# A change to a kernel

A Trainium2 kernel in Tile. Each change is traced through the code before it is run; then its result is given, and at the end why.

## The inputs

From the reference program:

~~~python
D_MODEL = 1024
BATCH = 1
SEQ = 256
DEPTH = 2
N_A_LAYERS = DEPTH // 2
N_B_LAYERS = DEPTH - N_A_LAYERS
D_SSM = D_MODEL
SSM_GROUP = 16
N_GROUPS = D_SSM // SSM_GROUP
STATE = 64
N_HEADS = 16
HEAD_DIM = 64
D_ATT = N_HEADS * HEAD_DIM
D_FF = 2816
CONV_W = 3
Q_BLOCK = 128
EPS = 1e-6
DT_MIN = 1e-3
DT_MAX = 1e-1
N_HEADS_A = 16
N_KV_A = 4
HEAD_DIM_A = 64
WINDOW = 128
N_HEADS_B = 8
KEY_DIM_B = 128
VAL_DIM_B = 128
CONV_K = 4
CHUNK = 64
NUM_BUCKETS = 32
MAX_DISTANCE = 128
DN_ALPHA = (2 * DEPTH) ** 0.25
DN_BETA = (8 * DEPTH) ** -0.25
LN_EPS = 1e-5
NORM_EPS = 1e-6
NEG_INF = -1e30
Q_A = N_HEADS_A * HEAD_DIM_A
KV_W = N_KV_A * HEAD_DIM_A
QK_B = N_HEADS_B * KEY_DIM_B
V_B = N_HEADS_B * VAL_DIM_B
CONV_CH = 2 * QK_B + V_B
SPLIT_SIZES = (Q_A, KV_W, KV_W, CONV_CH, N_HEADS_B, N_HEADS_B, V_B, 2 * D_MODEL)
N_IN = sum(SPLIT_SIZES)
SPLIT_POINTS = tuple(int(s) for s in np.cumsum(SPLIT_SIZES)[:-1])
_drawn_inputs = setup_inputs
def setup_inputs(seed=0):
    out = dict(first_inputs(seed))
    for name, value in second_inputs(seed + 1).items():
        if name != "x":
            out[name + "_2"] = value
    return out
def setup_inputs(seed=0):
    import zlib
    import numpy as np
    out = dict(_drawn_inputs(seed))
    spreads = {}
    factors = {'norm_mix': 5.139,
     'norm_ffn': 2.668,
     'norm_kv': 5.112,
     'norm_final': 2.723,
     'ssm_a_re': 8.0,
     'ssm_b_re': 3.231,
     'ssm_b_im': 3.204,
     'ssm_c_re': 3.255,
     'ssm_c_im': 3.207,
     'ffn_conv_b': 7.917,
     'dn_norm_g_2': 6.942,
     'sinks_2': 8.0,
     'rel_bias_2': 3.131}
    for name, (base, spread) in spreads.items():
        noise = np.random.default_rng([zlib.crc32(name.encode()), seed]).standard_normal(out[name].shape)
        drawn = base * np.exp(spread * noise) if base else spread * noise
        out[name] = __import__('jax').numpy.asarray(drawn.astype(out[name].dtype))
    for name, factor in factors.items():
        out[name] = (out[name] * factor).astype(out[name].dtype)
    return out
~~~

## The kernel

This version passes the check below. Parts that the changes do not touch are left out, as marked.

~~~python
from contextlib import ExitStack
import numpy as np
import concourse.bass as bass
import concourse.tile as tile
from concourse import mybir
from concourse._compat import with_exitstack
F32 = mybir.dt.float32
F32R = mybir.dt.float32r
AF = mybir.ActivationFunctionType
ALU = mybir.AluOpType
PSUM = bass.MemoryType.PSUM
P = 128
T = 256
D = 1024
KD = D // P
# ... lines 16 to 23 left out
    def matmul(self, out, lhsT, rhs, start, stop):
        n = int(np.prod(out.shape[1:]))
        self.now += max(n, T) / 2400 if rhs.dtype == F32R else max(n, 64) / 600
        self.pe.matmul(out, lhsT=lhsT, rhs=rhs, start=start, stop=stop)
# ... lines 28 to 30 left out
class Lane:
    def __init__(self, c, todo):
        self.c, self.todo, self.ready, self.want = c, list(todo), 0.0, None
    def free(self):
        return self.want is None or self.want in self.c.done
# ... lines 36 to 42 left out
def weave(c, tasks, fill, drain=False):
    pe, lanes, fill, want = c.pe, [Lane(c, t) for t in tasks], list(fill), None
    while True:
# ... lines 46 to 53 left out
        elif fill and (want is None or want in c.done):
# ... lines 55 to 61 left out
class Core:
    def __init__(self, ctx, tc, I, O):
        self.tc, self.nc, self.I, self.O = tc, tc.nc, I, O
        self.drams = 0
        self.const = self.pool(ctx, "const", 1)
        self.hp = [self.pool(ctx, "h0", 1)]
        self.tiny = self.pool(ctx, "tiny", 8)
        self.psum = self.pool(ctx, "psum", 8, space=PSUM)
        nc = self.nc
        self.pe, self.done, self.tails, self.aside = Tensor(nc.tensor), set(), [], iter(())
        self.early, self.norm = None, []
        self.ident = self.const.tile([P, P], F32, name="ident")
        nc.sync.dma_start(out=self.ident, in_=I["ident"])
        self.mhalf = self.const.tile([P, 1], F32, name="mhalf")
        nc.vector.memset(self.mhalf, -0.5)
    def dram(self, *sh):
        self.drams += 1
        return self.tc.dram_tile(list(sh), F32, name=f"scratch{self.drams}")
# ... lines 80 to 82 left out
    def pool(self, ctx, name, bufs, **kw):
        return ctx.enter_context(self.tc.tile_pool(name=name, bufs=bufs, **kw))
    def ps(self, *shape):
        b = self.psum.tile([P, 512], F32, name="ps")
        if not shape:
            return b
        n = int(np.prod(shape))
        names = "abc"[:len(shape)]
        return b[:, :n].rearrange(f"p ({' '.join(names)}) -> p {' '.join(names)}", **dict(zip(names, shape)))
    def weight_pools(self, ctx, raw, parts):
        self.raw, self.wp = self.pool(ctx, "raw", raw), self.pool(ctx, "wp", parts)
    def hold_pools(self, ctx, parts, raw=0):
        self.hold_raw = self.pool(ctx, "hraw", raw) if raw else self.raw
        self.hold = self.pool(ctx, "hold", parts)
    def norm_pools(self, ctx):
        self.nrm = self.pool(ctx, "nrm", 2)
        self.gain = self.pool(ctx, "gain", 2)
    def split(self, h, l, src, share=0):
        o = [self.nc.scalar.copy(out=h, in_=src).ins]
        n = src.shape[-1] - share
        for e, c in ((self.nc.vector, slice(0, n)), (self.nc.gpsimd, slice(n, None))):
            if c.start != src.shape[-1] and c.stop != 0:
                r = e.tensor_tensor(out=l[..., c], in0=src[..., c], in1=h.bitcast(F32)[..., c], op=ALU.subtract)
                o.append(r.ins)
        return o
    def unit(self, src, share=0, hold=False):
        raw = (self.hold_raw if hold else self.raw).tile([P, 1024], F32, name="raw")
        self.nc.sync.dma_start(out=raw, in_=src)
        pool = self.hold if hold else self.wp
        h = pool.tile([P, 1024], F32R, name="wh")
        l = pool.tile([P, 1024], F32R, name="wl")
        with self.behind_norm():
            self.split(h, l, raw, share)
        return h, l
    def behind_norm(self):
        order = ExitStack()
        for ins in self.norm:
# ... lines 120 to 126 left out
    def cols(self, out, w, x):
        for k in range(KD):
            a = slice(k * P, (k + 1) * P)
            self.mm3(out, (w[0][:, a], w[1][:, a]), (x[0][:, k, :], x[1][:, k, :]), k == 0, k == KD - 1)
    def rows(self, acc, w, t, g, start, stop, halves=(0, 1)):
        s = slice(t * P, (t + 1) * P)
        for n in halves:
            a = slice(n * 512, n * 512 + 512)
            self.mm3(acc[2 * t + n], (g[0][:, s], g[1][:, s]), (w[0][:, a], w[1][:, a]), start, stop)
    def cols_steps(self, out, w, x):
        for k in range(KD):
            a = slice(k * P, (k + 1) * P)
# ... lines 139 to 141 left out
    def toks(self, out, ws, x, t):
        s = slice(t * P, (t + 1) * P)
        for k in range(KD):
            a = slice((k % 4) * T, (k % 4) * T + T)
# ... lines 146 to 166 left out
        self.early = load
# ... lines 168 to 172 left out
    def act(self, **kw):
        return self.nc.scalar.activation(**kw)
# ... lines 175 to 184 left out
    def row_gemm(self, units, g, tail, hold=None, wait=lambda j: None, apart=True, share=0):
        n, held, acc, hold = units.shape[0], [], None, hold or HOLD
# ... lines 187 to 213 left out
    def rstd(self, ms, eps, scale=1.0):
# ... lines 215 to 224 left out
    def flip(self, hT, xn, t, halves=(0, 1)):
# ... lines 226 to 251 left out
    def ln(self, t, acc, scale, g, b):
        nc, x = self.nc, self.x
        stt = nc.vector.scalar_tensor_tensor
        st = self.tiny.tile([P, 2, 6], F32, name="st")
        pre = self.nrm.tile([P, D], F32, name="xn")
        halves = [slice(i * 512, (i + 1) * 512) for i in range(2)]
        for i, s in enumerate(halves):
            stt(out=pre[:, s], in0=acc[i], scalar=scale, in1=x[:, t, s], op0=ALU.mult, op1=ALU.add)
            nc.vector.bn_stats(out=st[:, i, :], in_=pre[:, s])
        mv = self.tiny.tile([P, 2], F32, name="mv")
        nc.vector.bn_aggr(out=mv, in_=st)
        r = self.rstd(mv[:, 1:2], LN_EPS)
        for s in halves:
            stt(out=pre[:, s], in0=pre[:, s], scalar=mv[:, 0:1], in1=g[:, s], op0=ALU.subtract, op1=ALU.mult)
        for s in halves:
            self.norm = [stt(out=x[:, t, s], in0=pre[:, s], scalar=r, in1=b[:, s], op0=ALU.mult, op1=ALU.add).ins]
# ... lines 268 to 279 left out
    def conv_gate(self, cw, cb):
        nc = self.nc
        def gate(pool, ps, m):
            g = ps[:, 0, :]
            a = pool.tile([P, T], F32, name="cv")
            nc.scalar.activation(out=a, in_=g, func=AF.Copy, scale=cw[:, 2, m:m + 1])
# ... lines 286 to 290 left out
            return s
        return gate
    def ffn(self, x, state, up, down, gate, tail, after):
        nc = self.nc
        with ExitStack() as ctx:
            self.hold_pools(ctx, HOLD)
            act, once = self.pool(ctx, "act", 4), self.pool(ctx, "once", 1)
            gp = self.pool(ctx, "gp", LAG + 2)
            acc, held, gts = [self.ps() for _ in range(4)], [], {}
            self.done.discard("first")
            def gated(m, ps):
                s = gate(act, ps, m)
# ... lines 303 to 306 left out
            def first():
                yield from self.behind(state, x)
                for c in range(2):
                    u = once.tile([P, 2, T], F32, name=f"u{c}")
                    nc.scalar.copy(out=u, in_=state[c][0])
                    state[c] = u
                self.done.add("first")
            def turn():
# ... lines 315 to 343 left out
            weave(self, [[turn()]], [first(), main()] + after, drain=True)
# ... lines 345 to 348 left out
HOLD = 6
MH, MR = 5, 2
TS = 8
NC = T // TS
NG, GC, NP = 64, 16, 64
SL = 3
# ... lines 355 to 370 left out
PI_B = float(np.float32(TWO_PI - PI_A))
PI_C = float(TWO_PI - PI_A - np.float32(TWO_PI - PI_A))
ROUND = 12582912.0
def ssm(c, yT, after):
    nc, I = c.nc, c.I
    V, S, G, PE = nc.vector, nc.scalar, nc.gpsimd, c.pe
    def tt(o, a, b, op, e=V):
        e.tensor_tensor(out=o, in0=a, in1=b, op=op)
        return o
    def stt(o, a, s, b, op0, op1):
        V.scalar_tensor_tensor(out=o, in0=a, scalar=s, in1=b, op0=op0, op1=op1)
        return o
    def ts(o, a, s1, s2, op0, op1=None):
        V.tensor_scalar(out=o, in0=a, scalar1=s1, scalar2=s2, op0=op0, **({} if op1 is None else dict(op1=op1)))
        return o
    def load(pool, name, *sh, src=None, e=nc.sync):
        t = pool.tile([P, *sh], F32, name=name)
        e.dma_start(out=t, in_=I[name] if src is None else src)
        return t
    with ExitStack() as ctx:
        one = c.pool(ctx, "s1", 1)
        W = one.tile([P, 2, TS + 1, NG], F32, name="W")
        Z = one.tile([P, 2, TS, NG], F32, name="Z")
        Er = one.tile([P, NG, NC], F32, name="Er")
        Es = one.tile([P, NG, NC], F32, name="Es")
        r8 = one.tile([P, NG], F32, name="r8")
        sg = one.tile([P, 1], F32, name="sg")
# ... lines 398 to 405 left out
        rows = [one.tile([P, 8 * P], F32, name=f"rows{i}") for i in range(2)]
        def row(i, n, part=NC):
            r = slice(i % 4 * 32, i % 4 * 32 + part)
            return rows[i // 4][r].rearrange("p (a b) -> p a b", b=n), c.ident[r, r]
        turn = one.tile([P, 2], F32, name="turn")
        turn_h, turn_l = (one.tile([P, NG], F32, name=n) for n in ("turnh", "turnl"))
        with ExitStack() as prep:
            c.norm_pools(prep)
            c.x = c.pool(prep, "x0", 1).tile([P, 2, D], F32, name="x")
# ... lines 415 to 422 left out
            S.dma_start(out=ldt, in_=I["ssm_log_dt"])
            ar, ai = load(sm, "ssm_ar", NG, e=S), load(sm, "ssm_ai", NG, e=S)
            for t in range(2):
                for i in range(2):
                    s = slice(i * 512, i * 512 + 512)
# ... lines 428 to 436 left out
            on = sm.tile([NG, P], F32, name="on")
# ... lines 438 to 576 left out
        def group(kt):
# ... lines 578 to 593 left out
            gt, ca = out
# ... lines 595 to 601 left out
            kr, _ = row(kt % SL, P, GC)
# ... lines 603 to 648 left out
            for hf in range(2):
                hs = slice(hf * 4, hf * 4 + 4)
                py = c.ps(4, P)
                for g in range(4):
                    gi = hf * 4 + g
                    PE.matmul(py[:NC, g, :], lhsT=U[:, kt, gi, :], rhs=m[:, gi, :], start=True, stop=False)
                    PE.matmul(py[:NC, g, :], lhsT=sx[:, gi, :], rhs=ca[:, gi, 1:, :], start=False, stop=True)
                S.copy(out=ys[:, :, hs, :].rearrange("c t g h -> c g t h"),
                       in_=py[:NC].rearrange("c g (t h) -> c g t h", t=TS))
# ... lines 658 to 662 left out
            stt(pre, uT[:, kt, :].rearrange("p (c t) -> p c t", t=TS), dsk[:, kt:kt + 1],
                pz.rearrange("p t c -> p c t"), ALU.mult, ALU.add)
            y = pre.rearrange("p c t -> p (c t)")
            S.activation(out=y, in_=y, func=AF.Gelu_apprx_tanh)
# ... lines 667 to 671 left out
class Glu:
# ... lines 673 to 677 left out
    def ahead(self):
        for _ in range(3 * (KD - 2)):
            yield next(self.gate_product)
    def gate(self, t, acc):
        for i in range(2):
            self.c.act(out=self.th[:, t, i * 512:i * 512 + 512], in_=acc[i], func=AF.Tanh, scale=0.5)
        yield 0
    def run(self, tail, after):
        c = self.c
        stt = c.nc.vector.scalar_tensor_tensor
        with ExitStack() as ctx:
            c.hold_pools(ctx, 4, 2)
            self.th = th = c.pool(ctx, "glu", 1).tile([P, 2, D], F32, name="th")
            def prod(t, acc):
                def update(i, s):
                    stt(out=th[:, t, s], in0=th[:, t, s], scalar=1.0, in1=acc[i], op0=ALU.add, op1=ALU.mult)
                    stt(out=c.x[:, t, s], in0=th[:, t, s], scalar=0.5, in1=c.x[:, t, s], op0=ALU.mult, op1=ALU.add)
                return tail(t, update)
            early, c.early = c.early, None
            def later():
                c.early = early
# ... lines 699 to 701 left out
def stick_breaking(c, hk, state, place_q, g_q, oT, after):
    nc, I = c.nc, c.I
    V, S, PE = nc.vector, nc.scalar, c.pe
    c.done = {"in0", "in1"}
    B = P + 1
    with ExitStack() as ctx:
        one = c.pool(ctx, "a1", 1)
        wk = c.pool(ctx, "a2", LANES)
        c.hold_pools(ctx, 4)
        kT = one.tile([P, KD, T], F32, name="kT")
        v = one.tile([P, 2, D], F32, name="v")
        qs = {}
        before = one.tile([P, P], F32, name="before")
        nc.sync.dma_start(out=before, in_=I["before"])
        begin = one.tile([P, 3 * B], F32, name="begin")
        V.memset(begin, 0.0)
# ... lines 718 to 724 left out
        def keys(m):
# ... lines 726 to 728 left out
            S.copy(out=kT[:, m, :], in_=pk)
        def turn():
            norm = c.norm
# ... lines 732 to 735 left out
            c.norm = norm
            yield 0
        def query(m):
# ... lines 739 to 742 left out
            S.activation(out=qs[m], in_=pq, func=AF.Copy, scale=0.125)
            c.done.add(f"k{m}")
        def value(n, p):
            S.activation(out=v[:, :, n * T:n * T + T], in_=p, func=AF.Copy, scale=0.5)
# ... lines 747 to 755 left out
        po, left = {}, {m: 2 for m in range(KD)}
        def head(i):
# ... lines 758 to 783 left out
            S.copy(out=wt, in_=pt)
            yield f"v{m // 2}"
            yield HOP
            if m not in po:
                po[m] = c.ps(T)
            PE.matmul(po[m][r, :P], lhsT=v[:, 0, f], rhs=wt[:, 0], start=True, stop=True)
            PE.matmul(po[m][r, P:], lhsT=v[:, 0, f], rhs=wt[:, 1], start=True, stop=False)
            PE.matmul(po[m][r, P:], lhsT=v[:, 1, f], rhs=wt[:, 2], start=False, stop=True)
            left[m] -= 1
            if left[m] == 0:
                c.split(oT[0][:, m, :], oT[1][:, m, :], po[m])
                c.done.add(f"o{m}")
        pair = lambda m: (keys(m), query(m))
        fill = [first(), keys(0), turn(), keys(1), query(0), query(1), *pair(2), *pair(3), *pair(4), *pair(5),
                *pair(6), *pair(7), values(2), values(3)]
        weave(c, [[head(i) for i in range(n, 16, LANES)] for n in range(LANES)], fill + after, drain=True)
CH = 64
NH = 8
NHH = NH // 2
# ... lines 803 to 805 left out
WR, WP = 3, 5
HM = 2.8
HM2 = 2.0
MAN = 1
QQ = (2, 2)
ORD = 2
VF = 14.0
KEEP = 0
# ... lines 814 to 820 stand in the diff
SH_QA = 0
SH_G = SH_B = SH_Z = 640
SH_S = 0
HOP = 2.4
def hybrid(c, i, hT, state, place):
    nc, I = c.nc, c.I
    V, S, G, PE = nc.vector, nc.scalar, nc.gpsimd, c.pe
    QW, QI = (nc.gpsimd, nc.scalar, nc.sync)[QQ[0]], (nc.gpsimd, nc.scalar, nc.sync)[QQ[1]]
    W = lambda n: I["w_in_2_" + n][i]
    tt = lambda o, a, b, op, e=V: e.tensor_tensor(out=o, in0=a, in1=b, op=op)
    stt = lambda o, a, s, b, op0, op1, e=V: e.scalar_tensor_tensor(out=o, in0=a, scalar=s, in1=b, op0=op0, op1=op1)
# ... lines 832 to 834 left out
    hop = lambda n=1: n * (HM2 if late else HM)
    with ExitStack() as ctx:
        one = c.pool(ctx, "m1", 1)
        small = c.pool(ctx, "mu", 4)
        pools = {n: c.pool(ctx, "m" + n, b) for n, b in (("k2", K2), ("k1", K1), ("keep1", KE1), ("keep2", KE2))}
        def tile_(kind, *sh, part=P):
            n = int(np.prod(sh))
            names = "abcd"[:len(sh)]
            t = pools[kind].tile([P, 512 if kind[-1] == "2" else 256], F32, name=kind)[:part, :n]
            return t.rearrange(f"p ({' '.join(names)}) -> p {' '.join(names)}", **dict(zip(names, sh)))
        k2 = lambda *sh, part=P: tile_("k2", *sh, part=part)
        k1 = lambda *sh, part=P: tile_("k1", *sh, part=part)
        keep2 = lambda *sh: tile_("keep2", *sh)
        keep1 = lambda *sh: tile_("keep1", *sh)
        col = lambda n, *sh, part=P: one.tile([part, *sh], F32, name=n)
        dtb = col("dtb", 1)
        nc.sync.dma_start(out=dtb, in_=I["dt_bias_2"][i])
        alog = col("alog", 2, part=NHH)
        nc.sync.dma_start(out=alog, in_=I["a_log_2"][i])
        cw = col("cw", 4, 24)
        nc.sync.dma_start(out=cw, in_=I["conv_w_2"][i])
        sel, cut, msk, lev, bd = c.mixer_consts
        sink = col("sink", 16)
        nc.sync.dma_start(out=sink, in_=I["sinks_2"][i].partition_broadcast(P))
        dng = col("dng", P)
        nc.sync.dma_start(out=dng, in_=I["dn_norm_g_2"][i].partition_broadcast(P))
        V.tensor_scalar(out=dng, in0=dng, scalar1=0.5, scalar2=None, op0=ALU.mult)
        beta = col("beta", T)
        sp, l1 = ([col(f"{n}{h}", T, part=NHH) for h in range(2)] for n in ("sp", "l1"))
        bcol = col("bcol", 2, 2, NHH)
        yaT = c.pair(place)
        full = [col(f"full{n}", 2, P) for n in range(LH)]
# ... lines 867 to 873 stand in the diff
            pb = c.ps(T)
            yield from c.cols_steps(pb, w, hx)
            for f in range(2):
                r = slice(64 * f, 64 * f + NHH)
                c.act(out=beta[r], in_=pb[r], func=AF.Tanh, scale=0.5)
                V.tensor_scalar(out=beta[r], in0=beta[r], scalar1=0.5, scalar2=0.5, op0=ALU.mult, op1=ALU.add)
                r = slice(64 * f + 32, 64 * f + 32 + NHH)
                S.activation(out=sp[f], in_=pb[r], func=AF.Identity, bias=dtb[r])
                S.activation(out=l1[f], in_=sp[f], func=AF.Abs)
                c.act(out=l1[f], in_=l1[f], func=AF.Exp, scale=-1.0)
                G.tensor_scalar(out=l1[f], in0=l1[f], scalar1=1.0, scalar2=1.0, op0=ALU.mult, op1=ALU.add)
        def beta_cols():
            for f in range(2):
                r, pt = slice(64 * f, 64 * f + NHH), c.ps(2, NHH)
# ... lines 888 to 890 left out
        def conv(f, n, m):
# ... lines 892 to 895 left out
            a = k1(T)
            S.activation(out=a, in_=p, func=AF.Copy, scale=cw[:, 3, src:src + 1])
            for d in (1, 2, 3):
                stt(a[:, d:], p[:, :T - d], cw[:, 3 - d, src:src + 1], a[:, d:], ALU.mult, ALU.add)
            h = k1(T)
            c.act(out=h, in_=a, func=AF.Tanh, scale=0.5)
            if n == 2:
                stt(h, h, 1.0, a, ALU.add, ALU.mult)
                return h
            if n == 1:
                kq[m] = keep2(2, T)
            stt(kq[m][:, 1 - n], h, 1.0, a, ALU.add, ALU.mult)
# ... lines 908 to 979 left out
        def window(j):
# ... lines 981 to 992 left out
            for e, h in enumerate(heads):
# ... lines 994 to 998 left out
                for b, a in cuts:
                    V.tensor_tensor_reduce(out=p[:, a], in0=s[:, a], in1=p[:, a], op0=ALU.add, op1=ALU.max,
                                           scale=1.0, scalar=sink[:, h:h + 1], accum_out=mx[:, e, b:b + 1])
# ... lines 1002 to 1027 left out
            tt(ot, o, sm.rearrange("p e b -> p b e")[:, :, :, None].to_broadcast([P, 2, 2, CH]), ALU.mult)
            yield hop()
# ... lines 1030 to 1036 left out
        def prep(f):
            yield f"kq{f}"
            pss = c.ps(2, T)
            sq = []
            for h in range(NHH):
                sq.append(k2(2, T))
                S.activation(out=sq[h], in_=kq[f * NHH + h], func=AF.Square)
            yield hop()
            for h in range(NHH):
                PE.matmul(pss[:NHH], lhsT=sel[:, h, :], rhs=sq[h], start=h == 0, stop=h == NHH - 1)
                yield 0.4
            lr = k2(2, T, part=NHH)
# ... lines 1049 to 1052 left out
            g = k1(T, part=NHH)
            stt(g, sp[f], 0.0, l1[f], ALU.max, ALU.add)
            V.tensor_scalar(out=g, in0=g, scalar1=alog[:, f:f + 1], scalar2=-1.0, op0=ALU.mult, op1=ALU.mult)
            gc = k1(T, part=NHH)
            V.tensor_tensor_scan(out=gc, data0=cut, data1=g, initial=0.0, op0=ALU.mult, op1=ALU.add)
            ra, rb = k2(2, T, part=NHH), k2(2, T, part=NHH)
# ... lines 1059 to 1081 stand in the diff
            cols = col(f"cols{f}", 3, 2, NHH)
            pt = c.ps(3, 2, NHH)
            for n, r in enumerate((ra[:, 0], rb[:, 0], rb[:, 1])):
                for t in range(2):
                    PE.transpose(pt[:, n, t, :], r[:, t * P:(t + 1) * P], c.ident[:NHH, :NHH])
            V.tensor_copy(out=cols, in_=pt)
            kf[f] = col(f"kf{f}", 2, 2, NHH)
            c.act(out=kf[f], in_=cols[:, 1:3], func=AF.Exp)
            tt(kf[f][:, 0], kf[f][:, 0], bcol[:, f], ALU.mult)
            lc = col(f"lc{f}", NHH, 2, 16)
            for h in range(NHH):
                m = f * NHH + h
                a = kq[m]
# ... lines 1095 to 1119 stand in the diff
            G.dma_start(out=d_l.rearrange("t b i j -> (b i) t j"), in_=lc.rearrange("p h t j -> p (h t) j"))
            ni = 16 * NHH
            li = col("li", 16, 16, part=ni)
            G.dma_start(out=li, in_=d_l.rearrange("t b i j -> (t b) i j"))
            ti = k2(2, 16, 16, part=ni)
            QI.dma_start(out=ti[:, 0], in_=I["eye16"])
            for j in range(15):
                n, w = 15 - j, j + 1
                u = small.tile([ni, 64], F32, name="u")[:, :n * w].rearrange("p (a b) -> p a b", b=w)
                tt(u, li[:, j + 1:, j:j + 1].to_broadcast([ni, n, w]), ti[:, 0, j:j + 1, :w].to_broadcast([ni, n, w]),
                   ALU.mult, G)
                tt(ti[:, 0, j + 1:, :w], ti[:, 0, j + 1:, :w], u, ALU.subtract, G)
            G.tensor_scalar(out=ti[:, 1].rearrange("p a b -> p b a"), in0=ti[:, 0], scalar1=1.0, scalar2=0.0,
                            op0=ALU.mult, op1=ALU.add)
            G.dma_start(out=d_t.rearrange("s t b i j -> (t b) s i j"), in_=ti)
            T16[f] = col(f"T16{f}", 2 * NHH, 2, 16)
            for s in range(2):
                G.dma_start(out=T16[f][:, :, s], in_=d_t[s].rearrange("t b i j -> (b i) t j"))
            yield PREP
            c.done.add(f"prep{f}")
        def head(f, h):
            yield f"prep{f}"
            m = f * NHH + h
            if m < LH:
                yield m * STAG
            a, la = kq[m], LA[m]
            D = k1(2, 2, CH)
            o = tt(D.rearrange("p t s (b j) -> p (t s) b j", j=16),
                   T16[f][:, 2 * h:2 * h + 2].rearrange("p t s j -> p (t s) j")[:, :, None].to_broadcast([P, 4, 4, 16]),
                   bd[:, None].to_broadcast([P, 4, 4, 16]), ALU.mult)
# ... lines 1150 to 1156 stand in the diff
                    PE.transpose(pt[:, t, :], a[:, 0, t * P:(t + 1) * P], c.ident)
                kt = k2(2, 2, P)
                for n in range(2):
                    if KTD and n == 0:
                        tt(kt[:, n], pt, kf[f][:, n, :, h, None].to_broadcast([P, 2, P]), ALU.mult)
                        continue
                    for t in range(2):
                        S.activation(out=kt[:, n, t], in_=pt[:, t], func=AF.Copy, scale=kf[f][:, n, t, h:h + 1])
                return kt
            chunks = [(n // 2, slice(n % 2 * CH, n % 2 * CH + CH)) for n in range(4)]
            yield hop()
            py = c.ps(2, CH)
            for t, r in chunks:
                PE.matmul(py[r, t], lhsT=L[r, 0, t], rhs=D[r, t, 1], start=True, stop=True)
            Y = k1(2, CH)
            S.copy(out=Y, in_=py)
            if KT == 0:
                kt = keys()
            yield hop()
            pd = c.ps(2, 2, CH)
            for t, r in chunks:
                PE.matmul(pd[r, t, 0], lhsT=Y[r, t], rhs=D[r, t, 0], start=True, stop=True)
                PE.matmul(pd[r, t, 1], lhsT=D[r, t, 0], rhs=Y[r, t], start=True, stop=True)
            tt(D, D, pd, ALU.subtract)
            if KT == 1:
                kt = keys()
            yield hop()
            py = c.ps(2, CH)
            for t, r in chunks:
                PE.matmul(py[r, t], lhsT=L[r, 1, t], rhs=D[r, t, 1], start=True, stop=True)
            S.copy(out=Y, in_=py)
# ... lines 1188 to 1199 stand in the diff
            for t in range(2):
                PE.matmul(pu[:, 0, t], lhsT=TT[:, t], rhs=bv[m][:, t], start=True, stop=True)
                PE.matmul(pu[:, 1, t], lhsT=kt[:, 0, t], rhs=TT[:, t], start=True, stop=True)
# ... lines 1203 to 1231 stand in the diff
                S.activation(out=ob[:, t], in_=po[:, t], func=AF.Square, accum_out=ss[:, t:t + 1])
            G.tensor_scalar(out=ss, in0=ss, scalar1=1.0 / P, scalar2=EPS, op0=ALU.mult, op1=ALU.add)
            G.tensor_tensor(out=ss, in0=ss, in1=c.mhalf.to_broadcast([P, 2]), op=ALU.pow)
            yield f"z{m // 2}"
            q = slice((h % 2) * P, (h % 2) * P + P)
            for t in range(2):
                stt(ob[:, t], po[:, t], ss[:, t:t + 1], zs[m // 2][:, t, q], ALU.mult, ALU.mult)
            yield hop(2)
# ... lines 1240 to 1242 left out
            o = keep2(2, T).bitcast(F32R)
            oT[m] = o[:, 0], o[:, 1]
            c.split(o[:, 0], o[:, 1], pt.rearrange("p b q -> p (b q)"))
        weave(c,
              [[prep(0)] * (n == 0) + [head(m // NHH, m % NHH) for m in range(n, NH, LH)] for n in range(LH)] +
# ... lines 1248 to 1251 left out
              {0: [z_first(), betas(), conv_half(0), qkv_a(), conv_half(1), z_gate(2), z_gate(3),
               gates(0, ca), gates(1, gb), branch_a()],
               1: [betas(), conv_half(0), z_first(), conv_half(1), qkv_a(), z_gate(2), z_gate(3),
               gates(0, ca), gates(1, gb), branch_a()],
               2: [z_first(), betas(), conv_half(0), conv_half(1), qkv_a(), z_gate(2), z_gate(3),
               gates(0, ca), gates(1, gb), branch_a()],
               3: [z_first(), betas(), conv_half(0), z_gate(2), z_gate(3), conv_half(1), qkv_a(),
               gates(0, ca), gates(1, gb), branch_a()],
               4: [z_first(), betas(), conv_half(0), gates(0, ca), conv_half(1), qkv_a(), z_gate(2), z_gate(3),
               gates(1, gb), branch_a()]}[ORD])
        cT = c.pair(place)
        def gate_b(m, p):
            stt(gb[m], gb[m], 1.0, p, ALU.add, ALU.mult)
            tt(gb[m], gb[m], ca[m], ALU.add)
            c.split(cT[0][:, m], cT[1][:, m], gb[m])
        for _ in branch(1, [oT[m] for m in range(NH)], gate_b):
            pass
    return cT
def mixer_inputs(c, pool):
    nc, I = c.nc, c.I
    def const(name, *sh, part=P):
# ... lines 1273 to 1279 stand in the diff
        rb = one.tile([32, 16], F32, name="rb")
        nc.gpsimd.dma_start(out=rb, in_=I["rel_bias_2"])
        hot = one.tile([32, 3 * P], F32, name="hot")
        nc.gpsimd.dma_start(out=hot, in_=I["buckets"])
# ... lines 1284 to 1286 left out
        ps = c.ps(3 * P)
        c.pe.matmul(ps[:16], lhsT=rb, rhs=hot, start=True, stop=True)
        nc.vector.tensor_tensor(out=neg, in0=neg, in1=ps[:16], op=ALU.add)
        ext = c.dram(16, 3 * P)
        c.d_bias = c.dram(16, P, 3 * P)
        nc.gpsimd.dma_start(out=ext, in_=neg)
        for h in range(0, 16, 4):
            nc.gpsimd.dma_start(out=c.d_bias[h:h + 4], in_=ext[h:h + 4, None, :].to_broadcast([4, P, 3 * P]))
@with_exitstack
def build(ctx, tc, I, O, stages):
    c = Core(ctx, tc, I, O)
    nc = tc.nc
    if MAN:
        ctx.enter_context(tc.manual_schedule(engines={mybir.EngineType.PE}))
    c.weight_pools(ctx, WR, WP)
    hT = swish = None
    if "ssm" in stages:
        yT = c.pair(0)
        swish = Glu(c, yT)
        ssm(c, yT, [swish.ahead()])
    c.x = x = c.pool(ctx, "x", 1).tile([P, 2, D], F32, name="x")
# ... lines 1308 to 1322 left out
    with ExitStack() as cn:
        c.norm_pools(cn)
        c.taps = c.pool(cn, "taps", 1)
        hT, state = first_block(c, swish, stages, lambda hT: ahead(0, hT))
        if hT is None:
# ... lines 1328 to 1334 left out
    for n, (_, kind, i, j) in enumerate(plan):
        if kind == "mix":
            cT = hybrid(c, i, hT, state, 1 - place)
        else:
            place = 1 - place
        with ExitStack() as cn:
            if kind == "mix":
                c.hold_pools(cn, MH, MR)
            c.norm_pools(cn)
            g, b = c.gains(I["ln_g_2"][i, j]), c.gains(I["ln_b_2"][i, j])
            nc.gpsimd.tensor_scalar(out=x, in0=x, scalar1=ALPHA, scalar2=0.0, op0=ALU.mult, op1=ALU.add)
            ho = c.pair(place)
            next_state, go = ahead(n + 1, ho)
            def tail(t, acc):
# ... lines 1349 to 1362 left out
def first_block(c, swish, stages, ahead):
    nc, I, x = c.nc, c.I, c.x
# ... lines 1365 to 1404 left out
    if "sba" in stages:
        oT = c.pair(0)
        g = c.gains(I["norm_ffn"][1])
        ho = []
        def early():
# ... lines 1410 to 1416 left out
        out = c.row_gemm(I["attn_w_o"], c.ktiles(oT), to_ffn, 4, wait=lambda j: f"o{max(j, 5)}")
        c.early = early
# ... lines 1419 to 1453 left out
def layout(inp):
# ... lines 1455 to 1471 left out
    o["count"] = np.broadcast_to(np.arange(NC, dtype=np.float32), (P, NC)).copy()
    o["before"] = np.tril(np.ones((P, P), np.float32), -1) * 2 - 1
# ... lines 1474 to 1478 left out
    o["kv_w_k"], o["kv_w_v"] = col_units(a["kv_w"][:, :D]), wide_units(a["kv_w"][:, D:])
# ... lines 1480 to 1482 left out
    o["ssm_w_glu"] = np.stack([row_units(w[:, :D]), row_units(w[:, D:])])
    for k in ("ln_g_2", "ln_b_2"):
        o[k] = a[k]
    c = np.cumsum([D, T, T, 3 * D, NH, NH, D])
    w = a["w_in_2"]
    qa, ka, va, qkv, be, dt, z, gate = np.split(w, c, axis=-1)
    heads = [k * 8 + j + e for k in range(2) for j in range(4) for e in (0, 4)]
    o["w_in_2_qa"] = col_units(qa.reshape(2, D, 16, CH)[:, :, heads].reshape(2, D, D))
    o["w_in_2_ka"] = col_units(ka)
    o["w_in_2_va"], o["w_in_2_z"] = wide_units(va), wide_units(z)
    o["w_in_2_qkv"], o["w_in_2_gate"] = col_units(qkv), col_units(gate)
    bd = np.zeros((2, D, P), np.float32)
    dtb = np.zeros((2, P, 1), np.float32)
    for f in range(2):
        h = slice(f * NHH, f * NHH + NHH)
        bd[:, :, 64 * f:64 * f + NHH] = be[:, :, h]
        bd[:, :, 64 * f + 32:64 * f + 32 + NHH] = dt[:, :, h]
        dtb[:, 64 * f + 32:64 * f + 32 + NHH, 0] = a["dt_bias_2"][:, h]
    o["w_in_2_bd"], o["dt_bias_2"] = col_units(bd)[:, 0], dtb
    o["a_log_2"] = np.ascontiguousarray(a["a_log_2"].reshape(2, 2, NHH).transpose(0, 2, 1))
    o["conv_w_2"] = np.ascontiguousarray(a["conv_w_2"].reshape(2, 4, 24, P).transpose(0, 3, 1, 2))
    wa = a["w_branch_a_2"].reshape(2, 16, CH, D)[:, heads].reshape(2, D, D)
    o["w_branch_2"] = np.stack([col_units(wa), col_units(a["w_branch_b_2"])])
# ... lines 1506 to 1518 stand in the diff
    exact = 16
    n = np.clip(rel, 1, None).astype(np.float32)
    far = exact + (np.log(n / np.float32(exact)) / np.float32(np.log(128 / exact)) * np.float32(exact)).astype(np.int32)
    bucket = np.where(rel < exact, rel, np.minimum(far, 31))
    o["buckets"] = ((np.arange(32)[:, None] == bucket[None]) & inside).astype(np.float32)
    o["band"] = np.broadcast_to(np.where(inside, 0, NEG).astype(np.float32), (16, 3 * P)).copy()
# ... lines 1525 to 1528 left out
def kernel(**inputs):
# ... lines 1530 to 1532 left out
    arrays, I = {}, {}
# ... lines 1534 to 1536 left out
        I[name] = nc.dram_tensor(f"in_{name}_dram", v.shape, mybir.dt.from_np(v.dtype), kind="ExternalInput").ap()
    out = nc.dram_tensor("out_0_dram", (T, D), F32, kind="ExternalOutput").ap()
# ... lines 1539 to 1541 left out
    return r.results[0]["out_0_dram"].reshape(1, T, D)
~~~

## The check

Each version is built for the chip and then run in the instruction-level simulator with its race detector on. The run must end, and the outputs must be finite and agree with the reference within bounds. A version can fail by a data race, a semaphore race, a deadlock, NaN or inf, wrong values, a read of memory that it has not written, or a refusal by the build. The simulator fills memory that was never written with NaN and refuses most reads of bytes that still belong to an earlier tile. Tile gives a tile its slot at its first write; tiles of one tag take their slots in the order in which the code first writes them, while other ready work may be reordered; a deadlock over slots is found when the kernel is built.

## Change 1, to the kernel above

~~~diff
--- before.py
+++ after.py
@@ -814,7 +814,7 @@
 STAG = 0
 KT = 0
 KTD = 0
-K2, K1, KE2, KE1 = 13, 17, 12, 25
+K2, K1, KE2, KE1 = 13, 14, 18, 17
 LH = 3
 LW = 2
 SH_C = (512, 512)
@@ -867,7 +867,8 @@
         for v in full:
             G.memset(v[:CH, :, CH:], 0.0)
             G.memset(v[CH:, :, :CH], 0.0)
-        kq, bv, LA, zs, qa, ka, ca, gb, oT, eg, kf, T16, vT = ({} for _ in range(13))
+        kq, bv, LA, zs, qa, ka, ca, gb, oT, kf, T16, vT = ({} for _ in range(12))
+        halves = (slice(0, CH), slice(CH, P))
         def betas():
             c.act(out=alog, in_=alog, func=AF.Exp)
             w = c.unit(W("bd"))
@@ -1059,23 +1060,15 @@
             stt(ra[:, 0], lr[:, 0], -0.5, gc, ALU.mult, ALU.subtract)
             stt(ra[:, 1], lr[:, 1], -0.5, gc, ALU.mult, ALU.add)
             V.tensor_scalar(out=ra[:, 1], in0=ra[:, 1], scalar1=float(-0.5 * np.log(P)), scalar2=None, op0=ALU.add)
-            rows, d_eg = c.dram(NHH, 2, 2 * T), c.dram(NHH, T // CH)
-            for e in range(2):
-                QW.dma_start(out=rows[:, e, :T], in_=ra.rearrange("h k (t e j) -> h (k t) e j", e=2, j=CH)[:, :, e])
-            QW.dma_start(out=rows[:, :, T:], in_=ra[:, 1:].to_broadcast([NHH, 2, T]))
+            rows = c.dram(NHH, 2 * T)
+            QW.dma_start(out=rows, in_=ra.rearrange("h k s -> h (k s)"))
             stt(rb[:, 0], lr[:, 0], -0.5, gc, ALU.mult, ALU.add)
-            n4 = lambda a: a.rearrange("p (n s) -> p n s", s=CH)
-            gl = n4(gc)[:, :, CH - 1:CH]
-            tt(n4(rb[:, 1]), n4(ra[:, 0]), gl.to_broadcast([NHH, T // CH, CH]), ALU.add)
-            egl = c.tiny.tile([NHH, T // CH], F32, name="egl")
-            c.act(out=egl, in_=gl[:, :, 0], func=AF.Exp)
-            QW.dma_start(out=d_eg, in_=egl)
-            eg[f] = col(f"eg{f}", NHH, T // CH)
-            G.dma_start(out=eg[f], in_=d_eg.partition_broadcast(P))
+            n2 = lambda a: a.rearrange("p (n s) -> p n s", s=P)
+            tt(n2(rb[:, 1]), n2(ra[:, 0]), n2(gc)[:, :, P - 1:].to_broadcast([NHH, 2, P]), ALU.add)
             rbs = []
             def load_row(h):
                 rbs.append(k2(2 * T))
-                G.dma_start(out=rbs[h], in_=rows[h, :, None].to_broadcast([2, CH, 2 * T]))
+                G.dma_start(out=rbs[h], in_=rows[h].partition_broadcast(P))
             load_row(0)
             load_row(1)
             yield hop(5)
@@ -1095,25 +1088,26 @@
                 rb_ = rbs[h]
                 if 0 < h < NHH - 1:
                     load_row(h + 1)
-                x = k1(2, 2, CH)
-                tt(x, rb_[:, :T].rearrange("p (k t j) -> p k t j", k=2, t=2), msk[:, :, None].to_broadcast([P, 2, 2, CH]),
-                   ALU.add)
+                x = k2(2, 2, P)
+                tt(x, rb_.rearrange("p (k t j) -> p k t j", k=2, t=2), msk[:, :, None].to_broadcast([P, 2, 2, P]), ALU.add)
                 for k in range(2):
                     for t in range(2):
                         c.act(out=x[:, k, t], in_=x[:, k, t], func=AF.Exp, bias=cols[:, 1 - k, t, h:h + 1])
                 c.act(out=rb_[:, T:], in_=rb_[:, T:], func=AF.Exp)
                 yield hop()
-                pg = c.ps(2, 2, CH)
-                for n in range(4):
-                    t, r, s = n // 2, slice(n % 2 * CH, n % 2 * CH + CH), slice(n * CH, n * CH + CH)
-                    PE.matmul(pg[r, t], lhsT=a[:, 0, s], rhs=a[:, :, s], start=True, stop=True)
+                pg = c.ps(2, 2, P)
+                for t in range(2):
+                    s = slice(t * P, t * P + P)
+                    PE.matmul(pg[:, t], lhsT=a[:, 0, s], rhs=a[:, :, s], start=True, stop=True)
                 tt(a[:, 1], a[:, 1], rb_[:, T:], ALU.mult)
-                LA[m] = keep1(2, 2, CH)
+                LA[m] = keep2(2, 2, P)
                 for t in range(2):
                     stt(LA[m][:, 0, t], pg[:, t, 0], bcol[:, f, t, h:h + 1], x[:, 0, t], ALU.mult, ALU.mult)
                 tt(LA[m][:, 1], pg[:, :, 1], x[:, 1], ALU.mult)
                 y = k1(2, 4, 16)
-                tt(y, LA[m][:, 0].rearrange("p t (b j) -> p t b j", j=16), bd[:, None].to_broadcast([P, 2, 4, 16]), ALU.mult)
+                for r in halves:
+                    tt(y[r], LA[m][r, 0, :, r].rearrange("p t (b j) -> p t b j", j=16),
+                       bd[r, None].to_broadcast([CH, 2, 4, 16]), ALU.mult)
                 V.tensor_reduce(out=lc[:, h], in_=y.rearrange("p t b j -> p t j b"), op=ALU.add,
                                 axis=mybir.AxisListType.X)
             d_l, d_t = c.dram(2 * NHH, 8, 16, 16), c.dram(2, 2 * NHH, 8, 16, 16)
@@ -1150,7 +1144,9 @@
             if KEEP:
                 c.tc.keep_in_program_order(o)
             L = k1(2, 2, CH)
-            tt(L, la[:, None, 0].to_broadcast([P, 2, 2, CH]), lev[:, :, None].to_broadcast([P, 2, 2, CH]), ALU.mult)
+            for r in halves:
+                tt(L[r], la[r, None, 0, :, r].to_broadcast([CH, 2, 2, CH]), lev[r, :, None].to_broadcast([CH, 2, 2, CH]),
+                   ALU.mult)
             def keys():
                 pt = c.ps(2, P)
                 for t in range(2):
@@ -1188,12 +1184,26 @@
             if KT == 2:
                 kt = keys()
             yield hop()
+            pd = c.ps(2, 2, CH)
+            for t, r in chunks:
+                if r.start == 0:
+                    PE.matmul(pd[r, t, 0], lhsT=Y[r, t], rhs=D[r, t, 0], start=True, stop=True)
+                PE.matmul(pd[r, t, 1], lhsT=D[r, t, 0], rhs=Y[r, t], start=True, stop=True)
+            TT = full[m % LH]
+            for r in halves[::-1]:
+                tt(TT[r, :, r], D[r, :, 1], pd[r, :, 1], ALU.subtract)
+            lo, hi = halves
+            tt(D[lo, :, 0], D[lo, :, 0], pd[lo, :, 0], ALU.subtract)
+            yield hop()
+            py = c.ps(2, CH)
+            for t in range(2):
+                PE.matmul(py[lo, t], lhsT=la[hi, 0, t, lo], rhs=TT[hi, t, hi], start=True, stop=True)
+            S.copy(out=Y[lo], in_=py[lo])
+            yield hop()
             pd = c.ps(2, CH)
-            for t, r in chunks:
-                PE.matmul(pd[r, t], lhsT=D[r, t, 0], rhs=Y[r, t], start=True, stop=True)
-            TT = full[m % LH]
-            for r in (slice(0, CH), slice(CH, P)):
-                tt(TT[r, :, r], D[r, :, 1], pd[r], ALU.subtract)
+            for t in range(2):
+                PE.matmul(pd[lo, t], lhsT=D[lo, t, 0], rhs=Y[lo, t], start=True, stop=True)
+            S.activation(out=TT[lo, :, hi], in_=pd[lo], func=AF.Copy, scale=-1.0)
             yield f"v{m}"
             yield hop()
             pu = c.ps(2, 2, P)
@@ -1203,29 +1213,19 @@
             uw = k2(2, 2, P)
             S.copy(out=uw, in_=pu)
             yield hop()
-            po = c.ps(2, P)
-            st = None
-            for n in range(4):
-                t, r = n // 2, slice((n % 2) * CH, (n % 2) * CH + CH)
-                vn = uw[r, 0, t]
-                if st is not None:
-                    ps = c.ps(P)
-                    PE.matmul(ps[r], lhsT=uw[:, 1, t, r], rhs=st, start=True, stop=True)
-                    tt(vn, vn, ps[r], ALU.subtract)
-                    yield hop()
-                so = st
-                if n < 3:
-                    ps = c.ps(P)
-                    PE.matmul(ps, lhsT=kt[r, 1, t], rhs=vn, start=True, stop=True)
-                    st = k1(P)
-                    if so is None:
-                        V.tensor_copy(out=st, in_=ps)
-                    else:
-                        stt(st, so, eg[f][:, h, n:n + 1], ps, ALU.mult, ALU.add)
-                PE.matmul(po[r, t], lhsT=la[r, 1, t], rhs=vn, start=True, stop=so is None)
-                if so is not None:
-                    PE.matmul(po[r, t], lhsT=a[:, 1, n * CH:n * CH + CH], rhs=so, start=False, stop=True)
-                yield hop()
+            po, ps = c.ps(2, P), c.ps(P)
+            PE.matmul(ps, lhsT=kt[:, 1, 0], rhs=uw[:, 0, 0], start=True, stop=True)
+            st = k1(P)
+            V.tensor_copy(out=st, in_=ps)
+            PE.matmul(po[:, 0], lhsT=la[:, 1, 0], rhs=uw[:, 0, 0], start=True, stop=True)
+            yield hop()
+            ps = c.ps(P)
+            PE.matmul(ps, lhsT=uw[:, 1, 1], rhs=st, start=True, stop=True)
+            tt(uw[:, 0, 1], uw[:, 0, 1], ps, ALU.subtract)
+            PE.matmul(po[:, 1], lhsT=a[:, 1, P:], rhs=st, start=True, stop=False)
+            yield hop()
+            PE.matmul(po[:, 1], lhsT=la[:, 1, 1], rhs=uw[:, 0, 1], start=False, stop=True)
+            yield hop()
             ss = c.tiny.tile([P, 2], F32, name="ss2")
             ob = k1(2, P)
             for t in range(2):
@@ -1273,7 +1273,7 @@
         t = pool.tile([part, *sh], F32, name=name)
         nc.gpsimd.dma_start(out=t, in_=I[name])
         return t
-    c.mixer_consts = (const("sel", NHH, NHH), const("cut", T, part=NHH), const("masks", 2, CH),
+    c.mixer_consts = (const("sel", NHH, NHH), const("cut", T, part=NHH), const("masks", 2, P),
                       const("levels", 2, CH), const("blocks", 4, 16))
     with ExitStack() as ctx:
         one = c.pool(ctx, "rb", 1)
@@ -1506,13 +1506,14 @@
     o["w_out_2"] = row_units(a["w_out_2"])
     for k in ("dn_norm_g_2", "sinks_2", "rel_bias_2"):
         o[k] = a[k]
-    row, column = np.arange(P)[:, None] % CH, np.arange(CH)[None]
+    row, column = np.arange(P)[:, None], np.arange(P)[None]
     o["masks"] = np.stack([np.where(column < row, 0, NEG), np.where(column >= row, 0, NEG)], 1).astype(np.float32)
+    row, column = row % CH, np.arange(CH)[None]
     level = lambda s: (row // (2 * s) == column // (2 * s)) & (row % (2 * s) >= s) & (column % (2 * s) < s)
     o["levels"] = np.stack([level(16), level(32)], 1).astype(np.float32)
     o["blocks"] = np.repeat((row // 16 == np.arange(4)[None])[:, :, None], 16, axis=2).astype(np.float32)
     o["sel"] = np.broadcast_to(np.eye(NHH, dtype=np.float32), (P, NHH, NHH)).copy()
-    o["cut"] = np.broadcast_to(np.arange(T) % CH != 0, (NHH, T)).astype(np.float32)
+    o["cut"] = np.broadcast_to(np.arange(T) % P != 0, (NHH, T)).astype(np.float32)
     o["eye16"] = np.broadcast_to(np.eye(16, dtype=np.float32), (16 * NHH, 16, 16)).copy()
     rel = 255 - np.arange(3 * P)
     inside = (rel >= 0) & (rel < P)
~~~

### Trace

**1. Hunks in order.**
- Pool counts: `k1` goes 17→14, `keep2` 12→18, `keep1` 25→17; `k2` stays 13.
- The `eg` dictionary goes and `halves` (0:64, 64:128) is added.
- `rows` becomes [4, 512]; `d_eg` and `egl` go; `rb[:, 1]` is formed over two blocks of 128; `load_row` broadcasts to 128 partitions.
- In the prep loop `x` becomes `k2(2, 2, P)`, `pg` fills a 512-column bank, `LA[m]` moves to `keep2(2, 2, P)`, and `y` is made in halves.
- `L` is made in halves.
- The inverse gains a 64→128 level through `py`, `Y`, `pd`, `TT`.
- The four-step state loop becomes two steps.
- The constants `masks` and `cut` change, with `row, column` redefined for levels and blocks.

**2. Space.** The four pools were 13·2048 + 17·1024 + 12·2048 + 25·1024 = 94208 bytes per partition. They become 26624 + 14336 + 36864 + 17408 = 95232. `masks` adds 512; the `eg` columns and the `egl` tag go away. Growth is about 1 KiB at most 1.5 KiB, and the rest of the total is in omitted lines. No sum can be formed.

**3. Rows through DRAM.** `ra` is [4, 2, 256]; `ra.rearrange("h k s -> h (k s)")` is [4, 512], matching `rows`. `rows[h].partition_broadcast(P)` fills a [128, 512] `k2` tile, all of it written. Columns 0:256 hold `ra[:,0]` and 256: hold `ra[:,1]`. Is the view in `x` right? `(k t j)` with j=128 gives 2·2·128 = 512, so k picks the row, t the block. `rb_[:, T:]` is `ra[:,1]`, as before. The in-place Exp on `rb_[:, T:]` is now on bytes that the add for `x` also reads; it stands after that add in the code, and Tile tracks the write after read. Closed.

**4. Decay values.** `cut` is zero at 0 and 128, so the scan `cut*prev + g` restarts per 128 block. For k=0 the exponent is `ra0_j + rb0_i` = gc_i − gc_j plus norms, kept where column < row, hence non-positive decay. For k=1 it is gc_j − gc_i with column >= row, again non-positive. The mask is added before Exp, so unkept entries underflow to 0. `rb[:,1]` = `ra0` + gc at 127 of its own block: `n2(gc)[:, :, P - 1:]` is [4, 2, 1], broadcast to [4, 2, 128]. No overflow arises from the longer block.

**5. `pg` and `LA`.** `pg[:, t]` is [128, 2, 128], 256 columns; t=0 and t=1 fill exactly one 2 KiB bank. Each is a single start/stop matmul, so the second one's clearing of bits harms nothing: only bits are cleared, as the Trainium skill's PSUM page states. `rhs=a[:, :, s]` has k at index 0 and q at 1, giving `pg[:, t, 0]` = kkᵀ and `pg[:, t, 1]` = kqᵀ. The scaling of `a[:, 1]` follows the matmuls in code and waits for them. `LA` is written whole: `[:, 0, t]` for both t, and `[:, 1]`. Each VectorE operation has one PSUM input.

**6. Halved views.** `LA[m][r, 0, :, r]` is [64, 2, 64], split to [64, 2, 4, 16]; `bd[r, None]` is [64, 1, 4, 16]. Both halves of `y` are written before the reduce. `la[r, None, 0, :, r]` is [64, 1, 2, 64] with t step 128; `lev[r, :, None]` is [64, 2, 1, 64]. Is three free dimensions with two inputs too many? The `D` operation with `[P, 4, 4, 16]` has an input of the same depth, and a 3-D pattern form exists. Inputs start in the same quadrant (0 or 64), so the two-quadrant hang does not apply.

**7. The last in-block level.** Take m=0, t=0. `Y` = L32ᵀ·D1, with D0=T and D1=Tᵀ. `pd[r,t,1]` = D0ᵀY = TᵀLᵀTᵀ for both halves; `pd[lo,t,0]` = YᵀD0 = TLT. `pd[hi, :, 0]` is never written; is it read? The reads are `pd[r, :, 1]` and `pd[lo, :, 0]` only. The update of `D[lo, :, 0]` waits for the matmuls that read old D0. Low and high chunks differ in row tile but write different quadrants, so one bank serves both.

**8. The new off-diagonal block.** T = [[A,0],[C,B]] with C = −B·L21·A; TT holds the transpose, so TT[lo,hi] should be −Aᵀ·L21ᵀ·Bᵀ.
- `lhsT=la[hi, 0, t, lo]` (64×64 at partition 64) with `rhs=TT[hi, t, hi]` gives L21ᵀBᵀ, written to `py[lo, t]`. Can rows 64:128 feed output partitions 0:64? The TensorE page takes the row tile from the operands' start and the column tile from the output's start, so (64, 0) is a legal pair. Both t share one row tile, and queue order covers them.
- `S.copy(out=Y[lo], in_=py[lo])` reads only written partitions.
- `lhsT=D[lo, t, 0]` now holds A, so `pd[lo, t]` = AᵀL21ᵀBᵀ.
- The activation with scale −1 writes `TT[lo, :, hi]`.

`TT[hi, :, lo]` stays at the memset zero, as a transpose needs. For m=3 the same `full[0]` is used in the same lane after head 0, and its corner is rewritten before `pu` reads. The sign and order agree.

**9. The two state steps.** `pu[:,0,t]` = T·bv, and `pu[:,1,t]` = kt0ᵀ·TT is [key, token]. Block 0 has no prior state: `ps` = kt1ᵀu, `st` its copy, `po[:,0]` from `la[:,1,0]`. Block 1: `ps` = wᵀst is subtracted from `uw[:,0,1]`; `po[:,1]` starts with `a[:, 1, P:]`·st, then accumulates `la[:,1,1]`·vn. Between these two PE writes into the `po` bank no other start lands there, since `po[:,0]` was issued earlier and a live tile keeps its bank. T=256 is two blocks, so no later state is needed. `kt` factors are per token and block.

**10. Names.** `eg` was read only in the removed loop among printed lines. `n4`, `gl`, `d_eg` are likewise gone. In `layout`, `level` reads `row, column` after their redefinition, so levels remain [128, 64]; `masks` comes out [128, 2, 128], matching `const("masks", 2, P)`.

**11. Slots.** Does `keep2` suffice? Eight `kq`, eight `LA` and any other users share 18; each finished head frees its `kq` and `LA` and takes one `oT`. `kq` and `LA` alone need 16, within 18. Whether `zs`, whose shape suits `keep2`, also draws from it is in omitted lines; four more would give 20 unless early heads finish before `LA[4..7]`. Three finished heads would bring that down to 17. `keep1` loses exactly the eight `LA` tiles: 25−8 = 17.

`k2` gains one `x`. At the `x` loop prep holds `rbs[h]`, `rbs[h+1]` and `x`, and three heads hold at most `kt` and `uw` each: 9 of 13, with the window's share unseen. `k1` loses `x` and the rolling `st`: formerly two states were live per head, now one; three lanes and `x` account for more than the three slots cut. No printed cycle forms.

**12. Weighing.** No printed line shows a fault. The riskiest new access is `py[lo, t]` contracting over `la[hi, 0, t, lo]` and `TT[hi, t, hi]`; it closes on `tt(TT[r, :, r], D[r, :, 1], pd[r, :, 1], ALU.subtract)`, which writes the high block first. The remaining risk is a slot deadlock in `keep2` or lack of space, both in unseen lines. The forecast is a pass.

Verdict before the run: it passes the check (chance of passing: 77 in 100).

### Result

The version deadlocked.

~~~text
DeadlockException: Deadlock detected!
Tile keep2_11668 (needed by I-11669, InstTensorScalarPtr from kernel.py::831) is waiting for a slot of tag 'keep2' (without tag= or offset=, a tile's tag is its name) of pool 'mkeep2' (bufs=18); all of that tag's slots are held by keep2_10058, keep2_10099, keep2_10140, keep2_10181, keep2_10585, keep2_10631, keep2_10672, keep2_10713, keep2_10845, keep2_10942, keep2_11021, keep2_11073, keep2_11362, keep2_11480, keep2_11535, keep2_11599, keep2_9967, keep2_9972.
Tile wh_12303 (needed by I-12305, InstTensorCopy from kernel.py::101) is waiting for a slot of tag 'wh' (without tag= or offset=, a tile's tag is its name) of pool 'wp' (bufs=5); all of that tag's slots are held by wh_11850, wh_11857, wh_12068, wh_12075, wh_12237.
Tile raw_12605 (needed by I-12606, InstDMACopy from kernel.py::110) is waiting for a slot of tag 'raw' (without tag= or offset=, a tile's tag is its name) of pool 'raw' (bufs=3); all of that tag's slots are held by raw_12301, raw_12407, raw_12476.
If the tiles on a line above must be live at the same time, raise bufs= for their tag or give some of them another tag.
  line 1540, in kernel: with tile.TileContext(nc, schedule_with_timeline_sim=True) as tc:
~~~

## Trying a fix

Step 11 names this fault: eight `kq`, eight `LA` and likely four `zs` make 20. All 18 slots of `mkeep2` are held while `keep2_11668` waits. The change moved eight `LA` tiles into a pool of 12 but added only six slots; the two missing must be supplied.

~~~diff
--- before.py
+++ after.py
@@ -815,5 +815,5 @@
 KT = 0
 KTD = 0
-K2, K1, KE2, KE1 = 13, 14, 18, 17
+K2, K1, KE2, KE1 = 13, 14, 20, 17
 LH = 3
 LW = 2
~~~

With 20 slots the former 12 remain beside eight for `LA`, so `keep2_11668` need not wait for a head to finish; the waits on `wh` and `raw` likely follow from it. The patch costs 4096 bytes per partition, taking the four pools to 99328. That may exceed the unseen total. `k1` at 14 and `keep1` at 17 could also hide a second slot deadlock. A pass is slightly more likely than not. Chance of passing: 57 in 100.

The patched version was refused by the build.

~~~text
ValueError: Not enough space for pool "mkeep2" with 40 kb per partition, max_allocated=0 in MemoryType.SB. There was 38.375 kb per partition left
  Pool allocated at kernel.py:84
  line 1541, in kernel: build(tc, I, {"out": out}, ALL)
~~~

### A second try, on top of the first

The first patch fell short, and its cause stays untested: the build stops before scheduling. The message says that `mkeep2` needs 40 KiB per partition where 38.375 KiB are left; 20 tiles of 512 float32 values take exactly 40 KiB. So 1.625 KiB, 1664 bytes, are missing. Eighteen slots took 36 KiB, and 19 would fit but lack a slot for the count of 20. A repair can free the bytes without cutting a working pool. In `m1`, `l1[f]` is `col("l1{f}", T, part=NHH)`, 1024 bytes, last read by the `stt` that forms `g` in `prep(f)`, as far as the printed lines show. `T16[f]`, 2·4·2·16 float32 values, is also 1024 bytes and is first written at the end of that same `prep(f)`. Giving both one name shares the slot for each `f` and frees 2048 bytes.

~~~diff
--- before.py
+++ after.py
@@ -1127,5 +1127,5 @@
                             op0=ALU.mult, op1=ALU.add)
             G.dma_start(out=d_t.rearrange("s t b i j -> (t b) s i j"), in_=ti)
-            T16[f] = col(f"T16{f}", 2 * NHH, 2, 16)
+            T16[f] = col(f"l1{f}", 2 * NHH, 2, 16)
             for s in range(2):
                 G.dma_start(out=T16[f][:, :, s], in_=d_t[s].rearrange("t b i j -> (b i) t j"))
~~~

`m1` shrinks by 2048 bytes, so 40.375 KiB should be left for the 40 KiB of `mkeep2`. The shared slot adds no cycle: `T16[f]` already depends on `g` through the decay rows and `LA`. Only 0.375 KiB remain, so a pool opened later in the mixer could be refused. The 20 slots meet their scheduler for the first time, and `k1` at 14 or `keep1` at 17 may still deadlock. A pass is more likely than not. Chance of passing: 66 in 100.

The patched version passed the check.

The run confirms that 20 `keep2` slots and the shared `m1` slot suffice in the simulator; the patched version was not run on a chip. It does not show that 20 is the least count, nor who held each slot; the four `zs` were a guess at left-out lines. The patch cures the fault and keeps the whole change, giving up 2048 bytes of spare room. `T16[f]` now waits for the last use of `l1[f]`, an order that the data already imposed.

## Why change 1 failed

The deciding rule is that all tiles of one tag share its `bufs` slots, which comes from Tile. Before the change, `LA[m]` drew on the 25 slots of `keep1`, so no `LA` tile could take one of the 12 that `kq` and the tag's other users had. The change took eight slots from the one tag and gave six to the other.

A slot that `kq[m]` or `LA[m]` holds returns only after its head's last reads, such as `lhsT=a[:, 1, P:]`. Tile gives a tag's slots in code order and `manual_schedule`, by its name, holds the tensor queue to it, so likely those reads stand behind work that needs the missing tile.

The first patch met a second limit: pools that are open together share the bytes of a partition, so slots have to be paid for. Tiles of one tag may follow each other in one slot when the later one is first written after the earlier one's last use. `l1[f]` and `T16[f]` do so.

On a chip. The build stops while the instructions are being ordered, so no program exists and nothing reaches a chip.

The trace in hindsight. Step 11 went wrong. It asked "Does `keep2` suffice?", reached "four more would give 20", and still ended "No printed cycle forms". It relied on "unless early heads finish before `LA[4..7]`" without checking that any head could finish by then.

Comparing the two sides of the move would have shown the shortfall: the step checked `keep1` as 25−8 = 17 and never set 12+8 = 20 against 18. Eight `kq` explain only eight of the old 12, so other tiles had probably been live in that tag; `oT[m]` is taken only after a head's last use of `kq[m]` and `LA[m]`, so it does not explain the rest.

"Three finished heads would bring that down to 17" is right as arithmetic, yet two already give 18, and neither count shows that the heads come in time.

Step 12 named a `keep2` deadlock as a remaining risk but weighed it too lightly. That risk did not lie only "in unseen lines": the counts 12 and 18 and the moved `LA[m]` are all in the printed diff. Steps 4, 8 and 9, on decay, the new inverse block and the two state steps, hold: the patched version runs those lines unchanged and passes.

To carry over. When a change moves tiles from one pool tag to another, add the moved count to the receiving tag's old `bufs`; if the new `bufs` is smaller, show that the old count had slots to spare or which release comes before the first write that would need the missing slot. If neither can be shown, treat a slot deadlock as a main risk; the old `bufs` need not be the least count.
